# A change to a kernel

A Trainium2 kernel in raw Bass. Each change is traced through the code before it is run; then its result is given, and at the end why.

## The inputs

From the reference program:

~~~python
D_MODEL = 1024
BATCH = 1
SEQ = 2048
DEPTH = 2
N_MIXERS = 2
N_ATTN_LAYERS = (DEPTH + 1) // 2
N_REC_LAYERS = DEPTH // 2
HEAD_DIM = 64
N_HEADS = D_MODEL // HEAD_DIM
N_KV_HEADS = 2
GROUP = N_HEADS // N_KV_HEADS
ATTN_WIDTH = N_HEADS * HEAD_DIM
KV_WIDTH = N_KV_HEADS * HEAD_DIM
ATTN_IN = 2 * ATTN_WIDTH + 2 * KV_WIDTH
WINDOW = 128
ATTN_BLOCK = 128
ROPE_THETA = 500000.0
ROPE_DIM = HEAD_DIM // 4
REC_HEADS = 8
REC_KEY_DIM = 128
REC_VALUE_DIM = D_MODEL // REC_HEADS
FORGET_DIM = REC_HEADS * REC_KEY_DIM
REC_WIDTH = REC_HEADS * REC_VALUE_DIM
REC_IN = 2 * FORGET_DIM + 2 * REC_WIDTH
REC_CHUNK = 32
NORM_EPS = 1e-6
DEPTH_2 = 1
D_MIX = D_MODEL
GLA_HEADS = 4
GLA_DK = 64
GLA_DV = 128
GLA_KW = GLA_HEADS * GLA_DK
GLA_VW = GLA_HEADS * GLA_DV
GLA_GATE_RANK = 16
GLA_TAU = 16.0
GLA_CHUNK = 64
RWKV_HEAD = 64
RWKV_W = D_MIX - GLA_VW
RWKV_HEADS = RWKV_W // RWKV_HEAD
RWKV_DECAY_RANK = 64
RWKV_A_RANK = 64
RWKV_GN_EPS = 64e-5
GLA_IN = sum(GLA_SPLITS)
def setup_inputs(seed=0):
    out = dict(first_inputs(seed))
    for name, value in second_inputs(seed + 1).items():
        if name != "x":
            out[name + "_2"] = value
    return out
def setup_inputs(seed=0):
    import zlib
    import numpy as np
    out = dict(_drawn_inputs(seed))
    spreads = {}
    factors = {'attn_sinks': 5.612,
     'rec_gnorm_w': 3.957,
     'gla_gate_bias_2': 4.971,
     'gla_norm_w_2': 4.459,
     'rwkv_w_up_2': 4.257,
     'rwkv_a0_2': 6.77,
     'rwkv_k_k_2': 4.081,
     'rwkv_k_a_2': 3.382,
     'rwkv_ln_w_2': 4.76,
     'rwkv_ln_b_2': 22.312}
    for name, (base, spread) in spreads.items():
        noise = np.random.default_rng([zlib.crc32(name.encode()), seed]).standard_normal(out[name].shape)
        drawn = base * np.exp(spread * noise) if base else spread * noise
        out[name] = __import__('jax').numpy.asarray(drawn.astype(out[name].dtype))
    for name, factor in factors.items():
        out[name] = (out[name] * factor).astype(out[name].dtype)
    return out
~~~

## The kernel

This version passes the check below. Parts that the changes do not touch are left out, as marked.

~~~python
import itertools
from contextlib import ExitStack
import numpy as np
import concourse.bass as bass
from concourse import mybir
F32 = mybir.dt.float32
F32R = mybir.dt.float32r
I32 = mybir.dt.int32
I8 = mybir.dt.int8
ACT = mybir.ActivationFunctionType
ALU = mybir.AluOpType
AX = mybir.AxisListType
P = 128
# ... lines 14 to 17 left out
G = 512
# ... lines 19 to 50 left out
for _name, (_, _, _n) in VECTORS.items():
# ... lines 52 to 58 left out
def constant_tables():
# ... lines 60 to 72 left out
    phases = {
        "common": {"ident": (s == t), "head_ones": (s // HD == t // HD), "ones": np.ones((P, P))},
# ... lines 75 to 96 left out
def bc(ap, axis, n):
# ... lines 98 to 100 left out
    return a.broadcast_to(shape)
# ... lines 102 to 104 left out
    def did(self, name):
        assert self.names[(self.n - self.base) % len(self.names)] == name, (name, self.names)
        self.n += 1
        return self.sem, self.each
    def by(self, name, unit=0):
        assert unit >= 0, (name, unit)
        return self.sem, self.each * (self.base + unit * len(self.names) + self.names.index(name) + 1)
# ... lines 112 to 120 left out
        before = self.order[i - len(self.aps)] if i >= len(self.aps) else None
# ... lines 122 to 132 left out
    for _ in gen:
# ... lines 134 to 142 left out
def act(e, out, a, f, bias=0.0, scale=1.0, accum=None):
    if accum is None:
        return e.activation(out, a, f, bias=bias, scale=scale)
    return e.activation(out, a, f, bias=bias, scale=scale, accum_out=accum)
# ... lines 147 to 150 left out
class Core:
# ... lines 152 to 155 left out
        self.before, self.freed, self.ready, self.moved, self.last_store, self.banks_free, self.head = [], [], [], [], None, [], None
# ... lines 157 to 170 left out
        self.arena = sb("arena", self.arena_words)
# ... lines 172 to 176 left out
    def c(self, name, phase="common"):
        o, w = self.at[phase][name]
        return self.tables[phase][:, o:o + w]
# ... lines 180 to 190 left out
    def room_cut(self, words):
        at = self.used
        return self.room(words), self.arena_cut[:, at:at + words]
    def rooms(self, n, words):
        return [self.room(words) for _ in range(n)]
    def steps(self, name, *names, each=1):
        if name not in self.known:
            self.known[name] = Steps(self.ctx.enter_context(self.nc.semaphore(name)), names, each)
        s = self.known[name]
        s.names, s.base = names, s.n
        if s not in self.every:
            self.every.append(s)
        return s
# ... lines 204 to 206 left out
        self.before = [s.end() for s in self.every if s.n and s not in kept]
# ... lines 208 to 214 left out
    def ln(self, out, a, bias=0.0, scale=1.0):
        if self.table != "ln":
            self.act.preload_act_table_set("natural_log_exp_and_others")
            self.table = "ln"
# ... lines 219 to 229 left out
def norm_steps(k):
    s = {"act": k.steps("norm_squares", "sq"), "dve": k.steps("norm_scale", "mean", "scaled"),
# ... lines 232 to 236 left out
    b, before = banks.take(f"h{half}", tile)
# ... lines 238 to 249 left out
def attention(k):
# ... lines 251 to 262 left out
    w_at = [k.room_cut(2 * 2 * WB) for _ in range(WN)]
# ... lines 264 to 284 left out
    prob, probT = k.rooms(2, QUAD * 2 * P), k.rooms(2, QUAD * 2 * P)
    stat = k.rooms(3, 6 * QUAD)
    th, ub = k.rooms(2, G), k.rooms(2, G)
# ... lines 288 to 392 left out
    def on_sp():
# ... lines 394 to 403 left out
        row = lambda out, src: sp.dma_start(out, src.unsqueeze(0).broadcast_to([P, src.shape[0]]))
# ... lines 405 to 517 left out
    def on_act():
        def rounded(n):
            if n < NG * PAIRS:
                a.wait_ge(*w_got[n % WN].by("in", n // WN))
                act(a, w_hi[n % WN], raw[n % WN], ACT.Copy).then_inc(*w_a.did("hi"))
        def na(t):
# ... lines 524 to 526 left out
            act(a, h_at(t), x_at(t), ACT.Square, accum=st[:, 4 * (t % 4):4 * (t % 4) + 1]).then_inc(*N["act"].did("sq"))
        def cut(g, c):
# ... lines 529 to 532 left out
            act(a, h_hi[g][:, c, :], k.hT[:, c, cols(g)], ACT.Copy).then_inc(*h_a.did("hi"))
# ... lines 534 to 561 left out
        def prep(t):
            for half in range(2):
# ... lines 564 to 566 left out
                act(a, qT[:, half * 512:(half + 1) * 512], banks.at(f"q{half}", t), ACT.Copy).then_inc(*Qa.did(f"q{half}"))
            kv = banks.at("k", t)[:, 0:2 * P].rearrange("p (g t) -> p g t", g=2)
            a.wait_ge(*Qpe.by("k", t))
            act(a, k_pair[t % 2][:, :, 1, :], kv, ACT.Copy)
            act(a, k_pair[(t + 1) % 2][:, :, 0, :], kv, ACT.Copy).then_inc(*Qa.did("k"))
        def scores(u):
            mx, ng, rs, se, dn, rc = stats(u)
            lo = view(u)[3]
            a.wait_ge(*s_v.by("ng", u))
            for h in range(QUAD):
                e = act(a, prob4(u)[:, h, lo:], prob4(u)[:, h, lo:], ACT.Exp, bias=ng[:, h:h + 1], accum=rs[:, h:h + 1])
# ... lines 578 to 580 left out
        def turn(u):
            for s in range(0 if u >= 4 else 1, 2):
# ... lines 583 to 588 left out
                act(a, probT4(u)[:, s], banks.at(f"t{s}", u).rearrange("p (h q) -> p h q", h=QUAD),
                    ACT.Copy).then_inc(*(t1_a if s else t0_a).did("t"))
        in_turn(na=na, lead=lead, cut=cut, fill=fill, angles=angles, prep=prep, scores=scores, turn=turn)
    def on_pool():
# ... lines 593 to 596 left out
        def rest(n):
            if n < NG * PAIRS:
                pool.wait_ge(*w_a.by("hi", n))
                for c in range(2):
                    ins = pool.tensor_tensor(w_lo[n % WN][:, c, :], raw[n % WN][:, c, :], w_hi[n % WN][:, c, :], ALU.subtract)
# ... lines 602 to 611 left out
    def on_dve():
# ... lines 613 to 644 left out
        def na(t):
            s0 = 4 * (t % 4)
            v.wait_ge(*N["act"].by("sq", t))
# ... lines 648 to 653 left out
        def cut(g, c):
            v.wait_ge(*h_a.by("hi", KC * g + c))
            v.tensor_tensor(k.hT_cut[:, c, cols(g)], k.hT[:, c, cols(g)], h_hi[g][:, c, :], ALU.subtract).then_inc(*h_v.did("lo"))
# ... lines 657 to 694 left out
        def rope(t):
# ... lines 696 to 703 left out
            cq, sq = bc(bc(csv[:, t, :], 1, 8), 1, 2), bc(bc(snv[:, t, :], 1, 8), 1, 2)
            v.wait_ge(*r_v.by("b", of_rows * (t // 4) + of_rows - 1))
            for i in range(2):
                v.tensor_tensor(qa[i], q2[i], cq, ALU.mult)
                v.tensor_tensor(qa[2 + i], q2[i], sq, ALU.mult)
# ... lines 709 to 712 left out
            v.tensor_tensor(k2[0], ka[0], ka[3], ALU.subtract)
            v.tensor_tensor(k2[1], ka[1], ka[2], ALU.add)
            v.tensor_tensor(q2[0], qa[0], qa[3], ALU.subtract)
# ... lines 716 to 721 left out
        def divide(u):
            mx, ng, rs, se, dn, rc = stats(u)
            lo = view(u)[3]
            v.wait_ge(*s_a.by("sink", u))
            v.tensor_tensor(dn, rs, se, ALU.add).then_inc(*d_v.did("sum"))
# ... lines 727 to 748 left out
        def scores(u):
            mx, ng, rs, se, dn, rc = stats(u)
# ... lines 751 to 767 left out
            v.tensor_tensor(se, sinks[:, h0:h0 + QUAD], mx, ALU.subtract).then_inc(*s_v.did("se"))
# ... lines 769 to 783 left out
def finish_layer(k, x_in, x_out, w_out, bias, post_w, next_w, last_w, h_out=None, head=None):
# ... lines 785 to 788 left out
    pairs, pairs_cut = (x.rearrange("p (c s n) -> p c s n", c=KC, s=2) for x in k.room_cut(2 * KC * D))
# ... lines 790 to 793 left out
    x_at, y_at, junk, st = k.rooms(2, D), k.rooms(2, D), k.room(D), k.room(16)
# ... lines 795 to 839 left out
    def on_sp():
# ... lines 841 to 869 left out
        for name, at, src in rows:
            sp.dma_start(at, src.unsqueeze(0).broadcast_to([P, D])).then_inc(*r_got.did("in"))
# ... lines 872 to 903 left out
    def on_act():
        def cut(t):
            act(a, part(k.hT_cut, t), part(k.oT, t), ACT.Copy).then_inc(*c_a.did("hi"))
        def rest(t):
            s0, y, x = 8 * (t % 2), y_at[t % 2], x_at[t % 2]
            if y_a is not None:
                for n in range(2):
# ... lines 911 to 913 left out
                    act(a, y[:, n * 512:(n + 1) * 512], banks.at(f"m{n}", t), ACT.Copy).then_inc(*y_a.did(f"y{n}"))
# ... lines 915 to 921 left out
        def rounded(c):
            a.wait_ge(*w_got[c].by("in"))
            act(a, wo_hi[:, c, :], wo[:, c, :], ACT.Copy).then_inc(*w_a.did("hi"))
# ... lines 925 to 936 left out
    def on_pool():
        def cut(t):
            pool.wait_ge(*c_a.by("hi", t))
            pool.tensor_tensor(part(k.oT_cut, t), part(k.oT, t), part(k.hT_cut, t), ALU.subtract).then_inc(*c_p.did("lo"))
# ... lines 941 to 952 left out
    def on_dve():
        def mean(t, which):
            s0 = 8 * (t % 2) + 4 * which
            v.wait_ge(*s_a.by(f"sq{which}", t))
# ... lines 957 to 988 left out
        v.tensor_tensor(part(k.oT_cut, 0), part(k.oT, 0), part(k.hT_cut, 0), ALU.subtract).then_inc(*c_v.did("lo"))
        for n, c in enumerate(early + later):
# ... lines 991 to 993 left out
            v.tensor_tensor(wo_lo[:, c, :], wo[:, c, :], wo_hi[:, c, :], ALU.subtract).then_inc(*w_v.did("lo"))
# ... lines 995 to 1011 left out
class RecurrenceHead:
# ... lines 1013 to 1016 left out
        self.rounded = {i: k.steps(f"wr{i}_rounded", "hi") for i, _ in self.order}
        self.rest = {i: k.steps(f"wr{i}_rest", "lo") for i, _ in self.order}
# ... lines 1019 to 1023 left out
        self.lo = {i: column(k.oT_cut, 2 * n) for n, (i, _) in enumerate(self.order)}
        self.hi = {i: column(k.oT_cut, 2 * n + 1) for n, (i, _) in enumerate(self.order)}
# ... lines 1026 to 1032 left out
    def on_act(self, t):
        a = self.k.act
        if t in (7, 8):
            i = self.order[t - 7][0]
            a.wait_ge(*self.got[i].by("in"))
            act(a, self.hi[i], self.raw[i], ACT.Copy).then_inc(*self.rounded[i].did("hi"))
        if t == 12:
            a.wait_ge(*self.rows_of(3))
            a.wait_ge(*self.products_of(11))
        if t in (12, 13):
            for c in range(4 * (t - 12), 4 * (t - 11)):
                act(a, self.h_hi[:, c, :], self.h[:, c, :], ACT.Copy).then_inc(*self.h_a.did("hi"))
    def on_pool(self, t):
        pool = self.k.pool
        if 8 <= t < 12:
            i = self.order[(t - 8) // 2][0]
            if t % 2 == 0:
                pool.wait_ge(*self.rounded[i].by("hi"))
            for quarter in (2 * (t % 2), 2 * (t % 2) + 1):
                c = slice(2 * quarter, 2 * quarter + 2)
                ins = pool.tensor_tensor(self.lo[i][:, c, :], self.raw[i][:, c, :], self.hi[i][:, c, :], ALU.subtract)
            if t % 2:
                ins.then_inc(*self.rest[i].did("lo"))
    def on_dve(self, t):
        v = self.k.dve
        for c in {12: (0, 1), 13: (2, 3, 4), 14: (5, 6, 7)}.get(t, ()):
            v.wait_ge(*self.h_a.by("hi", c))
            v.tensor_tensor(self.h_lo[:, c, :], self.h[:, c, :], self.h_hi[:, c, :], ALU.subtract).then_inc(*self.h_v.did("lo"))
    def on_pe(self, t, last_use):
        pe = self.k.pe
        if t < NT - 1:
            return
        for n, (i, name) in enumerate(self.order):
            pe.wait_ge(*last_use(n))
            pe.wait_ge(*self.rest[i].by("lo"))
            for c in range(KC):
                if n == 0:
                    pe.wait_ge(*self.h_v.by("lo", c))
                ins = product(pe, self.k.bank[n], (self.hi[i][:, c, :], self.lo[i][:, c, :]),
                              (self.h_hi[:, c, :], self.h_lo[:, c, :]), start=(c == 0), stop=(c == KC - 1))
            ins.then_inc(*self.products.did(name))
def recurrence(k):
    freed, head, banks_free = k.freed, k.head, k.banks_free
    early = [i for i, _ in head.order]
    k.phase(head.kept)
    nc, pe, a, v, pool, sp = k.nc, k.pe, k.act, k.dve, k.pool, k.sp
    w_in = k.ins["rec_w_in"][0]
    heads = D // RK
    w_at = [k.room_cut(2 * KC * RK) for _ in range(4)]
    raw = [x[0].rearrange("p (s c n) -> p s c n", s=2, c=KC)[:, 0] for x in w_at]
# ... lines 1083 to 1089 stand in the diff
    k.tables["recurrence"] = k.room(w)
    width = LEVELS * G // 2
    sel, sel_at = k.room(width // 4).bitcast(I8), k.oT[:, 0:4, G:G + width // 4]
    kept = k.room(heads * RK)
    lb = k.room(8 * KC)
    l0, l1, lm, bb, ab, nb = (lb[:, i * KC:(i + 1) * KC] for i in range(6))
    gn = k.room(1)
    fb, kb = Banks(k.bank[0:4]), Banks(k.bank[4:8])
    visits = [(half, h) for half in range(2) for h in range(heads)]
    UN = 2 * len(visits)
    unit = lambda u: (visits[u // 2][1], 2 * visits[u // 2][0] + u % 2)
    hi_of = lambda g: (k.oT_cut if g < NG // 2 else k.hT_cut)[:, :, ((g + NG // 2) % NG) * G:((g + NG // 2) % NG + 1) * G]
    cols = lambda g: slice(g * G, (g + 1) * G)
    view = lambda ap, H: ap.rearrange("p (n a i) -> p n a i", a=2, i=H)
    v4 = lambda ap: split_of(ap, 4)
    own = lambda make, at: [at[i] if i in at else make(i) for i in range(4)]
    w_got = own(lambda i: k.loads(f"wr{i}_loaded"), head.got)
    t_got, sel_got = k.loads("table_loaded"), k.loads("select_loaded")
    w_a = own(lambda i: k.steps(f"wr{i}_rounded", "hi"), head.rounded)
# ... lines 1109 to 1115 stand in the diff
    Fa = k.steps("front_scalar", "thf", "lg", "thq", "dx", "thz", "v")
# ... lines 1117 to 1125 stand in the diff
        s, name = at[kind]
        return s.by(name, u)
    def taken_back(kind, u):
        at = {"diag": (Bv, "diag"), "vt": (Ba, "vt"), "kt": (Bv, "kt"), "ds": (Bv, "st3"), "o": (Bv, "on"), "norm": (Ba, "ln")}
        s, name = at[kind] if kind in at else (Bv, kind)
        return s.by(name, u)
    def in_turn(front, back):
        run(front(0))
        for u in range(UN):
            merge((front(u + 1) if u + 1 < UN else None, 33), (back(u), 28))
    pieces = ((1, "f"), (0, "q"), (3, "z"), (2, "v"))
    name_of = dict(pieces)
    def turns(u):
        return unit(u + 1)[1] if u + 1 < UN and unit(u + 1)[0] == 0 else None
# ... lines 1140 to 1145 stand in the diff
                sp.wait_ge(*Fpe.by(name_of[i], 2 * visit - 1))
            h = visits[visit][1]
            sp.dma_start(raw[i], k.columns_of(w_in, i * D + h * RK, RK)).then_inc(*w_got[i].did("in"))
        for done in freed:
            sp.wait_ge(*done)
        for i, _ in pieces:
            if i not in early:
                load(i, 0)
        k.before.append(k.last_store())
        k.settle(sp)
        sp.dma_start(k.tables["recurrence"], k.ins["table"][:, o:o + w]).then_inc(*t_got.did("in"))
        sp.dma_start(sel_at, k.ins["select"].rearrange("p (a n) -> p a n", a=4)).then_inc(*sel_got.did("in"))
        for visit in range(1, len(visits)):
            for i, _ in pieces:
                load(i, visit)
    def on_pe():
        def project(i, name, u):
            h, g = unit(u)
            hi, lo = (head.hi[i], head.lo[i]) if u < 2 and i in early else (w_hi[i], w_lo[i])
            b, before = fb.take(name, u)
            if u % 2 == 0:
                pe.wait_ge(*w_p[i].by("lo", u // 2))
            if before is not None:
                pe.wait_ge(*taken_front(*before))
            for c in range(KC):
                if h == 0 and i == 1:
                    pe.wait_ge(*h_v.by("lo", g * KC + c))
                ins = product(pe, b, (hi[:, c, :], lo[:, c, :]), (hi_of(g)[:, c, :], k.hT_cut[:, c, cols(g)]),
                              start=(c == 0), stop=(c == KC - 1))
                if c == KC - 1:
                    ins.then_inc(*Fpe.did(name))
                yield
        def front(u):
            for i, name in pieces:
                if u or i not in early:
                    yield from project(i, name, u)
            if u == 0:
                pe.wait_ge(*banks_free[1])
        def back(u):
            h, g = unit(u)
            q, kk, vv = q_at[u % 2], k_at[u % 2], v_at[u % 2]
            yield
            b, before = kb.take("diag", u)
# ... lines 1189 to 1194 left out
            ins.then_inc(*Bpe.did("diag"))
            yield
            b, before = kb.take("vt", u)
# ... lines 1198 to 1203 left out
            ins.then_inc(*Bpe.did("vt"))
            yield
            for l in range(LEVELS):
# ... lines 1207 to 1210 left out
                e = e0_at if l == 0 else e_of(u, l - 1)
# ... lines 1212 to 1219 left out
                S = P if H == CH else LOW
                for i in range(G // W):
                    first, t0 = i * W % P, i * W
                    ins = pe.matmul(b[first:first + S, t0 // 2:(t0 + W) // 2], e[:, t0:t0 + S], view(e[:, t0:t0 + W], H)[:, :, 1, :],
                                    start=True, stop=True)
                ins.then_inc(*Bpe.did(f"l{l}"))
                if l in (2, 5):
                    for _ in range(3):
                        yield
            yield
            b, before = kb.take("kt", u)
            pe.wait_ge(*Bv.by("dk", u))
            if before is not None:
                pe.wait_ge(*taken_back(*before))
            for j in range(4):
                sl = slice(j * P, (j + 1) * P)
                ins = pe.transpose(b[:, sl], d_of(u, 6)[:, sl], k.c("ident"))
            ins.then_inc(*Bpe.did("kt"))
            for _ in range(4):
                yield
            b, before = kb.take("ds", u)
            pe.wait_ge(*Bv.by("kt", u))
            pe.wait_ge(*Ba.by("vt", u))
            if before is not None:
                pe.wait_ge(*taken_back(*before))
            for j in range(4):
                sl = slice(j * P, (j + 1) * P)
                ins = pe.matmul(b[:, sl], kt_at[:, sl], vv[:, sl], start=True, stop=True)
            ins.then_inc(*Bpe.did("ds"))
            for _ in range(3):
                yield
            b, before = kb.take("o", u)
            pe.wait_ge(*Bv.by("s6", u))
            if before is not None:
                pe.wait_ge(*taken_back(*before))
            for j in range(4):
                sl = slice(j * P, (j + 1) * P)
                old = old_state(u, j)
                ins = pe.matmul(b[:, sl], vv[:, sl], sc_at[:, sl], start=True, stop=old is None)
                if old is not None:
                    if j:
                        pe.wait_ge(*Bv.by(f"st{j - 1}", u))
                    ins = pe.matmul(b[:, sl], old, qt_at[:, sl], start=False, stop=True)
# ... lines 1263 to 1276 stand in the diff
    places = {}
    def place_states():
        i = 0
        for u in range(UN):
            h, g = unit(u)
            for j in range(4):
                if j == 3 and g == NG // 2 - 1:
                    places[u, j] = kept[:, h * RK:(h + 1) * RK]
                else:
                    places[u, j] = state[i % 5]
                    i += 1
    def old_state(u, j):
        h, g = unit(u)
        if j:
            return places[u, j - 1]
        if g == 0:
            return None
        return kept[:, h * RK:(h + 1) * RK] if g == NG // 2 else places[u - 1, 3]
    def on_act():
        def split(i, visit):
            a.wait_ge(*w_got[i].by("in", visit))
            act(a, w_hi[i], raw[i], ACT.Copy).then_inc(*w_a[i].did("hi"))
        def round_h(g, c, after=None):
            if after is not None:
                a.wait_ge(*Fpe.by("v", after))
            act(a, hi_of(g)[:, c, :], k.hT[:, c, cols(g)], ACT.Copy).then_inc(*h_a.did("hi"))
        def front(u):
            h, g = unit(u)
            visit = u // 2
            for t in range(33):
                if t == 1 and u % 2 == 0 and u:
                    split(3, visit)
                if t == 8:
                    a.wait_ge(*Fpe.by("f", u))
                    if u:
                        a.wait_ge(*Fv.by("b", u - 1))
                    else:
                        a.wait_ge(*set_v.by("ab"))
                    k.tanh(tf_at, fb.at("f", u), scale=0.5).then_inc(*Fa.did("thf"))
                    a.wait_ge(*Fa.by("thf", u))
                    k.ln(lg_at, tf_at, bias=ab[:, h:h + 1], scale=bb[:, h:h + 1]).then_inc(*Fa.did("lg"))
                if t == 16:
                    a.wait_ge(*Fpe.by("q", u))
# ... lines 1320 to 1324 left out
                if t == 17 and u % 2 and u + 1 < UN:
                    split(1, visit + 1)
                if t == 23:
                    a.wait_ge(*Fp.by("d", u))
                    act(a, e0_at, e0_at, ACT.Exp).then_inc(*Fa.did("dx"))
                if t == 24:
                    a.wait_ge(*Fpe.by("z", u))
                    if u:
                        a.wait_ge(*Bpe.by("vt", u - 1))
                    k.tanh(th(u, 1), fb.at("z", u), scale=0.5).then_inc(*Fa.did("thz"))
                if t == 25 and u % 2 and u + 1 < UN:
                    split(0, visit + 1)
                if 25 <= t and turns(u) is not None:
                    round_h(turns(u), t - 25, u - 1 if u else None)
                yield
            a.wait_ge(*Fv.by("q", u))
            a.wait_ge(*Fpe.by("v", u))
            act(a, th(u, 2), fb.at("v", u), ACT.Copy).then_inc(*Fa.did("v"))
        def level(u, l):
            a.wait_ge(*Bp.by(f"d{l}", u))
            act(a, d_of(u, l - 1), d_of(u, l - 1), ACT.Exp).then_inc(*Ba.did(f"dx{l}"))
        def back(u):
            h, g = unit(u)
            level(u, 1)
            yield
            yield
            yield
            for l in range(LEVELS):
                if l + 2 < LEVELS:
                    level(u, l + 2)
                    yield
                    if l == 0:
                        a.wait_ge(*Bpe.by("vt", u))
                        act(a, v_at[u % 2], kb.at("vt", u), ACT.Copy).then_inc(*Ba.did("vt"))
                elif l + 2 == LEVELS:
                    if u:
                        a.wait_ge(*Bv.by("st3", u - 1))
                    act(a, eb_at, b_at[u % 2], ACT.Exp).then_inc(*Ba.did("eb"))
                    a.wait_ge(*Bp.by("dk", u))
                    act(a, d_of(u, 6), d_of(u, 6), ACT.Exp).then_inc(*Ba.did("dk"))
                    yield
                yield
            for _ in range(9):
# ... lines 1368 to 1384 stand in the diff
        act(a, l1, l1, ACT.Exp).then_inc(*set_a.did("l1"))
        in_turn(front, back)
    def on_pool():
        def split(i, visit, quarter):
            c = slice(2 * quarter, 2 * quarter + 2)
            if quarter == 0:
                pool.wait_ge(*w_a[i].by("hi", visit))
            ins = pool.tensor_tensor(w_lo[i][:, c, :], raw[i][:, c, :], w_hi[i][:, c, :], ALU.subtract)
            if quarter == 3:
                ins.then_inc(*w_p[i].did("lo"))
        def differences(u, l, d):
            H = 1 << l
            b4, d4 = view(b_at[u % 2], H), view(d, H)
            ref = bc(b4[:, :, 0, H - 1], 2, H)
            pool.tensor_tensor(d4[:, :, 0, :], ref, b4[:, :, 0, :], ALU.subtract)
            return pool.tensor_tensor(d4[:, :, 1, :], b4[:, :, 1, :], ref, ALU.subtract)
        def front(u):
            visit = u // 2
            for t in range(33):
                if u % 2 == 0 and u:
                    if t in (2, 5, 8, 11):
                        split(3, visit, (t - 2) // 3)
                    if 18 <= t < 22:
                        split(2, visit, t - 18)
                if u % 2 and u + 1 < UN:
                    if 18 <= t < 22:
                        split(1, visit + 1, t - 18)
                    if 26 <= t < 30:
                        split(0, visit + 1, t - 26)
                if t == 22:
                    pool.wait_ge(*Fv.by("b", u))
                    if u:
                        pool.wait_ge(*Bpe.by("l0", u - 1))
                    differences(u, 0, e0_at).then_inc(*Fp.did("d"))
                yield
        def level(u, l):
            if l == 1 and u:
                pool.wait_ge(*Bv.by("e2_6", u - 1))
            if l == 2 and u:
                pool.wait_ge(*Bpe.by("kt", u - 1))
            if l == 3 and u:
                pool.wait_ge(*Bv.by("on", u - 1))
            if l >= 4:
                pool.wait_ge(*Bv.by(f"e2_{l - 3}", u))
            differences(u, l, d_of(u, l - 1)).then_inc(*Bp.did(f"d{l}"))
        def back(u):
# ... lines 1431 to 1434 left out
            for l in range(LEVELS):
# ... lines 1436 to 1438 left out
                elif l + 2 == LEVELS:
                    b = b_at[u % 2]
                    pool.wait_ge(*Bv.by("e2_4", u))
                    pool.tensor_tensor(v4(d_of(u, 6)), bc(v4(b)[:, :, P - 1], 2, P), v4(b), ALU.subtract).then_inc(*Bp.did("dk"))
# ... lines 1443 to 1446 left out
        for i, _ in pieces:
# ... lines 1448 to 1452 left out
    def on_dve():
        def rest_h(g, c):
            v.wait_ge(*h_a.by("hi", g * KC + c))
            v.tensor_tensor(k.hT_cut[:, c, cols(g)], k.hT[:, c, cols(g)], hi_of(g)[:, c, :],
                            ALU.subtract).then_inc(*h_v.did("lo"))
        def front(u):
            h, g = unit(u)
            q, kk, b, z = q_at[u % 2], k_at[u % 2], b_at[u % 2], z_at[u % 2]
            for t in range(33):
# ... lines 1462 to 1469 left out
                if t == 25:
                    v.wait_ge(*Fa.by("dx", u))
# ... lines 1472 to 1482 left out
            v.tensor_tensor(e4[:, :, 0, :], d4[:, :, 0, :], view(k_at[u % 2], H)[:, :, 0, :], ALU.mult).then_inc(*s.did(first))
            v.tensor_tensor(e4[:, :, 1, :], d4[:, :, 1, :], view(q_at[u % 2], H)[:, :, 1, :], ALU.mult).then_inc(*s.did(second))
        def level(u, l):
            v.wait_ge(*Ba.by(f"dx{l}", u))
            halves(u, l, e_of(u, l - 1), d_of(u, l - 1), Bv, f"e1_{l}", f"e2_{l}")
        def back(u):
            h, g = unit(u)
            q, kk, b, z = q_at[u % 2], k_at[u % 2], b_at[u % 2], z_at[u % 2]
            level(u, 1)
            yield
            v.wait_ge(*Bpe.by("diag", u))
            v.tensor_tensor(v4(sc_at), v4(kb.at("diag", u)), bc(k.c("ident"), 1, 4), ALU.mult).then_inc(*Bv.did("diag"))
            yield
            yield
            for l in range(LEVELS):
                H = 1 << l
                if l + 2 < LEVELS:
                    level(u, l + 2)
                    yield
                elif l + 2 == LEVELS:
                    d = d_of(u, 6)
                    v.wait_ge(*Ba.by("eb", u))
                    v.tensor_tensor(qt_at, q, eb_at, ALU.mult).then_inc(*Bv.did("qt"))
                    v.wait_ge(*Ba.by("dk", u))
                    v.tensor_tensor(d, d, kk, ALU.mult).then_inc(*Bv.did("dk"))
                    yield
                v.wait_ge(*Bpe.by(f"l{l}", u))
                v.wait_ge(*Bv.by(f"s{l - 1}" if l else "diag", u))
                v.copy_predicated(out=view(sc_at, H)[:, :, 1, :],
                                  mask=sel[:, l * G // 2:(l + 1) * G // 2].rearrange("p (n i) -> p n i", i=H),
                                  data=kb.at(f"s{l}", u)[:, 0:G // 2].rearrange("p (n i) -> p n i", i=H)).then_inc(*Bv.did(f"s{l}"))
                yield
            v.wait_ge(*Bpe.by("kt", u))
            v.tensor_copy(kt_at, kb.at("kt", u)).then_inc(*Bv.did("kt"))
            for _ in range(4):
                yield
            bs = kb.at("ds", u)
            v.wait_ge(*Bpe.by("ds", u))
            for j in range(4):
                sl, old, new = slice(j * P, (j + 1) * P), old_state(u, j), places[u, j]
                if j:
                    v.wait_ge(*Bv.by(f"st{j - 1}", u))
                if old is None:
# ... lines 1526 to 1532 stand in the diff
            v.wait_ge(*Bv.by("on", u))
            if u == 0:
                v.wait_ge(*Fpe.by("q", 1))
            stt(v, k.oT[:, h, cols(g)], e_of(u, 6), gn, z, ALU.mult, ALU.mult).then_inc(*Bv.did("out"))
            yield
        k.settle(v)
        v.wait_ge(*t_got.by("in"))
        v.wait_ge(*sel_got.by("in"))
        v.tensor_copy(sel.rearrange("p (a n) -> p a n", a=4), sel_at).then_inc(*set_v.did("sel"))
        v.tensor_copy(l0, k.cols("lb0")).then_inc(*set_v.did("lb0"))
        v.tensor_copy(l1, k.cols("lb1")).then_inc(*set_v.did("lb1"))
        v.tensor_copy(gn, k.cols("rec_gn")).then_inc(*set_v.did("gn"))
        v.wait_ge(*set_v.by("gn"))
        ts(v, gn, gn, 0.5, ALU.mult).then_inc(*set_v.did("half"))
        v.tensor_tensor(lm, l0, l1, ALU.max).then_inc(*set_v.did("max"))
        v.wait_ge(*set_v.by("max"))
        v.tensor_tensor(l0, l0, lm, ALU.subtract).then_inc(*set_v.did("x0"))
        v.tensor_tensor(l1, l1, lm, ALU.subtract).then_inc(*set_v.did("x1"))
        v.wait_ge(*set_a.by("l1"))
        v.tensor_tensor(lm, l0, l1, ALU.add).then_inc(*set_v.did("sum"))
        v.wait_ge(*set_v.by("sum"))
        v.reciprocal(lm, lm).then_inc(*set_v.did("rc"))
        v.wait_ge(*set_v.by("rc"))
        v.tensor_tensor(l1, l1, lm, ALU.mult).then_inc(*set_v.did("share"))
        v.wait_ge(*set_v.by("share"))
        ts(v, bb, l1, -0.5, ALU.mult, 0.5, ALU.add).then_inc(*set_v.did("bb"))
        v.wait_ge(*set_v.by("bb"))
        ts(v, nb, bb, -1.0, ALU.mult).then_inc(*set_v.did("nb"))
        ts(v, ab, l1, 1e-7, ALU.max).then_inc(*set_v.did("least"))
        v.wait_ge(*set_v.by("least"))
        v.tensor_tensor(ab, ab, bb, ALU.add).then_inc(*set_v.did("ab"))
        in_turn(front, back)
    place_states()
    on_sp()
    on_pe()
    on_act()
    on_pool()
    on_dve()
    k.freed = [(i, Fpe.by(name, UN - 1)) for i, name in pieces]
    k.ready = [Fpe.by("v", UN - 2), Bv.by("out", UN // 2 - 1)]
def gla(k):
    freed = k.freed
    k.phase()
    nc, pe, a, v, pool, sp = k.nc, k.pe, k.act, k.dve, k.pool, k.sp
    w_in = k.ins["w_in_2"][0]
    fb, kb = Banks(k.bank[0:3]), Banks(k.bank[3:8])
    wide = k.room_cut(4 * KC * P)
    w_at = [k.room_cut(2 * KC * P) for _ in range(3)]
# ... lines 1581 to 1592 left out
    q_at, eb_at, v_at = (k.rooms(2, n) for n in (G, G, 2 * G))
    ki_at, ks_at, kt_at, sc_at, s_at = k.room(G), k.room(G), k.room(G), k.rooms(2, G), k.room(8 * P)
    n_at, kept = k.rooms(2, G), k.rooms(2, P)
# ... lines 1596 to 1621 left out
    Fa = k.steps("gla_front_scalar", "abs", "ex", "lp", "eb", "en", "v0", "es", "v1", "th0", "th1")
    Fv = k.steps("gla_front_vector", "low", "gate", "b", "ki", "ks", "q", "z0", "z1")
    Fp = k.steps("gla_front_pool", "es")
    Bpe = k.steps("gla_back_products", "kt", "s", "d", "o", "n0", "n1")
    Ba = k.steps("gla_back_scalar", "kt", "sq0", "sq1", "ln0", "rs0", "ln1", "rs1")
    Bv = k.steps("gla_back_vector", "s0", "s1", "st0", *(f"st{i}" for i in range(1, 9)), "on0", "out0", "on1", "out1")
# ... lines 1628 to 1633 left out
    def taken_back(kind, u):
        at = {"kt": (Ba, "kt"), "s0": (Bv, "s0"), "s1": (Bv, "s1"), "d0": (Bv, "st8"), "d1": (Bv, "st8"),
              "o0": (Bv, "on0"), "o1": (Bv, "on1"), "n0": (Ba, "ln0"), "n1": (Ba, "ln1")}
# ... lines 1637 to 1686 left out
    def on_pe():
# ... lines 1688 to 1751 left out
        def back(u):
            g, p = units[u]
            yield
            b = back_bank("kt", u)
# ... lines 1756 to 1758 left out
            ins.then_inc(*Bpe.did("kt"))
# ... lines 1760 to 1765 left out
            ins.then_inc(*Bpe.did("s"))
            yield
            b2 = [back_bank(f"d{h}", u) for h in range(2)]
            pe.wait_ge(*Ba.by("kt", u))
# ... lines 1770 to 1776 left out
            ins.then_inc(*Bpe.did("d"))
# ... lines 1778 to 1794 left out
            ins.then_inc(*Bpe.did("o"))
            yield
            yield
            for h in range(2):
                b = back_bank(f"n{h}", u)
                pe.wait_ge(*Ba.by(f"sq{h}", u))
                pe.matmul(b, k.c("ones"), n_at[h], start=True, stop=True).then_inc(*Bpe.did(f"n{h}"))
# ... lines 1802 to 1804 left out
    def on_act():
        def split(n):
            if n < BN:
# ... lines 1808 to 1810 left out
                act(a, w_hi[n % 3], raw[n % 3], ACT.Copy).then_inc(*w_a.did("hi"))
# ... lines 1812 to 1818 left out
        def wide_split(u):
# ... lines 1820 to 1824 left out
            act(a, v_hi, v_raw, ACT.Copy).then_inc(*wv_a.did("hi"))
        def round_h(g, c):
            if g in (1, 2):
                a.wait_ge(*Fpe.by("z1" if c == KC - 1 else f"z1_{c}", 2 * g - 1))
            act(a, hi_of(g, c), k.hT[:, c, cols_of(g)], ACT.Copy).then_inc(*h_a.did("hi"))
# ... lines 1830 to 1833 left out
        def low_kept(g):
# ... lines 1835 to 1837 left out
            act(a, low, fb.at("low", g), ACT.Copy).then_inc(*l_a.did("low"))
        def front(u):
            g, p = units[u]
            def gate():
# ... lines 1842 to 1848 left out
                k.ln(t1, t1, bias=1.0).then_inc(*Fa.did("lp"))
            def decays():
# ... lines 1851 to 1853 left out
                act(a, eb_at[u % 2], b_at, ACT.Exp, scale=1.0 / 16).then_inc(*Fa.did("eb"))
# ... lines 1855 to 1862 left out
            for n in range(2):
# ... lines 1864 to 1870 left out
                if u >= 2 and n == 0:
                    a.wait_ge(*Bpe.by("o", u - 2))
                act(a, vvv(u)[:, 2 * n:2 * n + 2, :], fb.at(f"v{n}", u).rearrange("p (u n) -> p u n", u=2),
                    ACT.Copy).then_inc(*Fa.did(f"v{n}"))
# ... lines 1875 to 1892 left out
        def back(u):
            yield
            a.wait_ge(*Bpe.by("kt", u))
            act(a, kt_at, kb.at("kt", u), ACT.Copy).then_inc(*Ba.did("kt"))
            for _ in range(4 + units[u][1]):
                yield
            a.wait_ge(*Bpe.by("o", u))
            for h in range(2):
                if u:
                    a.wait_ge(*Bv.by(f"out{h}", u - 1))
                act(a, n_at[h], kb.at(f"o{h}", u), ACT.Square).then_inc(*Ba.did(f"sq{h}"))
            yield
            yield
            for h in range(2):
                a.wait_ge(*Bpe.by(f"n{h}", u))
                k.ln(n_at[h], kb.at(f"n{h}", u), bias=k.eps_col(EPS), scale=1.0 / P).then_inc(*Ba.did(f"ln{h}"))
                a.wait_ge(*Ba.by(f"ln{h}", u))
                act(a, n_at[h], n_at[h], ACT.Exp, scale=-0.5).then_inc(*Ba.did(f"rs{h}"))
# ... lines 1911 to 1918 left out
    def on_pool():
        def split(n):
            if n < BN:
                pool.wait_ge(*w_a.by("hi", n))
                for c in range(0, KC, 2):
                    ins = pool.tensor_tensor(w_lo[n % 3][:, c:c + 2, :], raw[n % 3][:, c:c + 2, :], w_hi[n % 3][:, c:c + 2, :], ALU.subtract)
# ... lines 1925 to 1932 left out
        def wide_split(u, chunks):
# ... lines 1934 to 1936 left out
            for c in chunks:
                pool.tensor_tensor(v_lo[:, c, :], v_raw[:, c, :], v_hi[:, c, :], ALU.subtract).then_inc(*wv_p.did(f"lo{c}"))
        def front(u):
            yield
            for i in range(16):
                if i == 5:
# ... lines 1943 to 1945 left out
                    pool.tensor_tensor(c8(es), bc(c8(b_at)[:, :, CH - 1], 2, CH), c8(b_at), ALU.subtract).then_inc(*Fp.did("es"))
# ... lines 1947 to 1958 left out
    def on_dve():
# ... lines 1960 to 1962 left out
        def rest_h(g, c):
            v.wait_ge(*h_a.by("hi", g * KC + c))
            v.tensor_tensor(lo_of(g, c), k.hT[:, c, cols_of(g)], hi_of(g, c), ALU.subtract).then_inc(*h_v.did("lo"))
# ... lines 1966 to 1970 left out
        def front(u):
# ... lines 1972 to 1975 left out
            def sums():
                v.wait_ge(*Fa.by("lp", u))
                v.wait_ge(*Fv.by("low", u))
                v.tensor_tensor(t2, t2, t1, ALU.subtract).then_inc(*Fv.did("gate"))
# ... lines 1980 to 1993 left out
            if u:
                v.wait_ge(*Bpe.by("s", u - 1))
# ... lines 1996 to 1999 left out
            if u >= 2:
                v.wait_ge(*Bpe.by("o", u - 2))
# ... lines 2002 to 2014 left out
        def back(u):
# ... lines 2016 to 2018 left out
            v.wait_ge(*Bpe.by("s", u))
            if u:
                v.wait_ge(*Bpe.by("o", u - 1))
# ... lines 2022 to 2027 left out
            v.tensor_copy(s3[:, 0, :], first).then_inc(*Bv.did("st0"))
            v.wait_ge(*Bpe.by("d", u))
# ... lines 2030 to 2035 left out
            for h in range(2):
                yield
                v.wait_ge(*Ba.by(f"rs{h}", u))
                v.tensor_tensor(n_at[h], kb.at(f"o{h}", u), n_at[h], ALU.mult).then_inc(*Bv.did(f"on{h}"))
                v.wait_ge(*Bv.by(f"on{h}", u))
# ... lines 2041 to 2065 left out
def delta_rule(k, h_saved):
# ... lines 2067 to 2079 left out
    rooms = lambda n, words: [room(words) for _ in range(n)]
    w_at = [k.room_cut(2 * KC * P) for _ in range(3)]
# ... lines 2082 to 2091 left out
    ends, left = rooms(4, 8), room(16)
    kept, ring = rooms(4, CH), rooms(8, CH)
    sh = room(G + 1)
    kf, r_at, gl, av, kat, tz = (room(G) for _ in range(6))
    vf_at = rooms(2, G)
    b_at, sq, kk_at, rk_at, tt, eb, en = (room(G) for _ in range(7))
    ar_at, beta, kappa, bon_at = rooms(2, 2 * G), room(G), room(G), rooms(3, G)
    SW = G // 2
    tm_at, rh_at, m_at, xz_at = rooms(2, 3 * SW), rooms(2, 2 * SW), rooms(2, 4 * SW), rooms(2, 2 * SW)
    t1_at, wu_at = rooms(2, SW), room(2 * SW)
    gt_at, bu_at, rp_at, yi_at = (rooms(2, SW) for _ in range(4))
# ... lines 2103 to 2136 left out
    Fa = k.steps("d_front_scalar", "k0", "k1", "k2", "w0", "a0", "gl", "kat", "av", "sq", "r0", "r1", "r2", "ln", "rs",
                 "al", "eb", "en", "end", "v0", "v1", "v2", "z")
# ... lines 2139 to 2147 left out
    Ca = k.steps("d_carry_scalar", "sq", "ln", "rs")
    Cv = k.steps("d_carry_vector", "s0", "s1", "s2", "s3", "y", "mu", "yn", "ylw", "ybn", "out")
    def taken(kind, n):
        at = {"w": (g_v, "w"), "w0": (Fa, "w0"), "a0": (Fa, "a0"), "z": (Fv, "z"), "r": (Fv, "r"), "k": (Fv, "k"), "v": (Fv, "v"),
# ... lines 2152 to 2156 left out
              "c": (Cv, "s3"), "y": (Cv, "y"), "mean": (Cv, "mu"), "var": (Ca, "ln")}
# ... lines 2158 to 2208 left out
    def on_pe():
# ... lines 2210 to 2216 left out
        def block(kind, g, p, steps, mid={}):
# ... lines 2218 to 2232 left out
        def front(i):
# ... lines 2234 to 2249 left out
            def squares():
                b = bank(cb, "ss", u)
                pe.wait_ge(*Fa.by("sq", u))
                mm(b, k.c("head_ones"), sq, start=True, stop=True).then_inc(*Fpe.did("ss"))
# ... lines 2254 to 2368 left out
        def carry(s):
# ... lines 2370 to 2394 left out
            pe.wait_ge(*Ca.by("sq", s))
# ... lines 2396 to 2398 left out
    def on_act():
        def split(n):
            if n < len(blocks):
# ... lines 2402 to 2404 left out
                act(a, w_hi[n % 3], raw[n % 3], ACT.Copy).then_inc(*w_a.did("hi"))
# ... lines 2406 to 2413 left out
        def round_h(g, c):
# ... lines 2415 to 2418 left out
            act(a, hi_of(g, c), k.hT[:, c, cols_of(g)], ACT.Copy).then_inc(*h_a.did("hi"))
# ... lines 2420 to 2423 left out
        def shifted(kind, b, slot, j, steps, tag, before, after):
            if before is not None:
                a.wait_ge(*before)
            act(a, sh[:, 0:1], left[:, slot:slot + 1], ACT.Copy).then_inc(*steps.did(f"{tag}0"))
# ... lines 2428 to 2431 left out
        def front(i):
# ... lines 2433 to 2441 left out
            def roots():
                a.wait_ge(*Fv.by("max", u))
                k.ln(sq, sq).then_inc(*Fa.did("ln"))
                a.wait_ge(*Fa.by("ln", u))
                act(a, sq, sq, ACT.Exp, bias=k.eps_col(NINE_LN2), scale=-0.5).then_inc(*Fa.did("rs"))
            def decays():
# ... lines 2448 to 2451 left out
                act(a, eb, b_at, ACT.Exp).then_inc(*Fa.did("eb"))
# ... lines 2453 to 2455 left out
                a.wait_ge(*Fa.by("eb", u))
                act(a, ends[u % 4], eb.rearrange("p (n t) -> p n t", t=CH)[:, :, CH - 1], ACT.Copy).then_inc(*Fa.did("end"))
            if i % 2 == 0:
# ... lines 2459 to 2472 left out
                act(a, gl, gl, ACT.Copy, bias=-c_ln, scale=-c_ln).then_inc(*Fa.did("gl"))
# ... lines 2474 to 2476 left out
                act(a, av, av, ACT.Copy, bias=0.5, scale=0.5).then_inc(*Fa.did("av"))
                a.wait_ge(*Fv.by("k", u))
                act(a, sq, kf, ACT.Square, scale=col("kk", p)).then_inc(*Fa.did("sq"))
# ... lines 2480 to 2490 left out
        def scores(s):
# ... lines 2492 to 2494 left out
            act(a, rh4(s)[:, :, :, 0:64], sb.at("tr0", s)[:, 0:SW].rearrange("p (j h t) -> p j h t", j=2, h=2), ACT.Copy).then_inc(*Sa.did("a"))
            act(a, tm_at[s % 2][:, 0:SW], sb.at("tr0", s)[:, SW:2 * SW], ACT.Copy).then_inc(*Sa.did("be"))
            act(a, tm_at[s % 2][:, SW:3 * SW], sb.at("tr1", s), ACT.Copy).then_inc(*Sa.did("kv"))
            yield
        def solve(s):
            a.wait_ge(*Vpe.by("lk", s))
            act(a, rh4(s)[:, :, :, 64:128], sb.at("lk", s)[:, 0:SW].rearrange("p (j h t) -> p j h t", j=2, h=2), ACT.Copy).then_inc(*Va.did("lk"))
# ... lines 2502 to 2504 left out
            act(a, wu_at, sb.at("wu", s), ACT.Copy).then_inc(*Va.did("wu"))
# ... lines 2506 to 2510 left out
            for c in range(2):
                act(a, jct(yi_at[s % 2])[:, :, c], sb.at(f"ry{c}", s)[:, P:2 * P].rearrange("p (j t) -> p j t", j=2),
                    ACT.Copy).then_inc(*Va.did(f"yi{c}"))
            yield
        def carry(s):
# ... lines 2516 to 2518 left out
            act(a, sq_at, y_at, ACT.Square).then_inc(*Ca.did("sq"))
            yield
            a.wait_ge(*Cpe.by("var", s))
            k.ln(sq_at, cb.at("var", s)[:, 0:SW], bias=k.eps_col(GN_EPS), scale=1.0 / HD).then_inc(*Ca.did("ln"))
            a.wait_ge(*Ca.by("ln", s))
            act(a, sq_at, sq_at, ACT.Exp, scale=-0.5).then_inc(*Ca.did("rs"))
# ... lines 2525 to 2532 left out
    def on_pool():
        def split(n):
            if n < len(blocks):
                pool.wait_ge(*w_a.by("hi", n))
                for c in range(0, KC, 2):
                    ins = pool.tensor_tensor(w_lo[n % 3][:, c:c + 2, :], raw[n % 3][:, c:c + 2, :], w_hi[n % 3][:, c:c + 2, :], ALU.subtract)
# ... lines 2539 to 2547 left out
        def front(i):
            u = i // 2
            g, p = groups[u]
            def before_decay():
# ... lines 2552 to 2554 left out
                pool.tensor_tensor(tt, b_at, gl, ALU.subtract).then_inc(*Fp.did("t"))
# ... lines 2556 to 2573 left out
    def on_dve():
        def rest_h(g, c):
# ... lines 2576 to 2578 left out
            v.tensor_tensor(lo_of(g, c), k.hT[:, c, cols_of(g)], hi_of(g, c), ALU.subtract).then_inc(*h_v.did("lo"))
# ... lines 2580 to 2590 left out
        def front(i):
# ... lines 2592 to 2604 left out
            def most():
                v.wait_ge(*Fpe.by("ss", u))
                ts(v, sq, cb.at("ss", u), 1e-24, ALU.max, 2.0 ** 18, ALU.mult).then_inc(*Fv.did("max"))
            def unit_keys():
                v.wait_ge(*Fa.by("rs", u))
                v.wait_ge(*Fv.by("r", u))
                stt(v, kk_at, kf, col("kk", p), sq, ALU.mult, ALU.mult).then_inc(*Fv.did("kk"))
                stt(v, rk_at, r_at, col("rk", p), kat, ALU.mult, ALU.mult).then_inc(*Fv.did("rkp"))
            def reads():
# ... lines 2614 to 2617 left out
                v.wait_ge(*Fa.by("eb", u))
                for c in range(2):
                    v.tensor_tensor(swapped(ar[1], 1 - c), swapped(r_at, c), swapped(eb, c), ALU.mult).then_inc(*Fv.did(f"rho{c}"))
# ... lines 2621 to 2631 left out
            if i % 2 == 0:
# ... lines 2633 to 2639 left out
                if u:
                    v.wait_ge(*Fa.by("sq", u - 1))
# ... lines 2642 to 2703 left out
        def carry(s):
# ... lines 2705 to 2718 left out
            v.wait_ge(*Ca.by("rs", s))
# ... lines 2720 to 2792 left out
~~~

## The check

Each version is built for the chip and then run in the instruction-level simulator with its race detector on. The run must end, and the outputs must be finite and agree with the reference within bounds. A version can fail by a data race, a semaphore race, a deadlock, NaN or inf, wrong values, a read of memory that it has not written, or a refusal by the build. The simulator fills memory that was never written with NaN and refuses most reads of bytes that still belong to an earlier tile.

## Change 1, to the kernel above

~~~diff
--- before.py
+++ after.py
@@ -1083,7 +1083,10 @@
     w_lo, w_hi = ([x[1].rearrange("p (s c n) -> p s c n", s=2, c=KC)[:, s] for x in w_at] for s in range(2))
     q_at, k_at, b_at, z_at, v_at, th_at = (k.rooms(2, G) for _ in range(6))
     tf_at, lg_at = k.room(G), k.room(G)
-    d_at, e_at = k.rooms(3, G), k.rooms(3, G)
+    d_two, e_two = [k.room_cut(G) for _ in range(3)], [k.room_cut(G) for _ in range(3)]
+    d_at, d_cut, e_at, e_cut = ([x[i] for x in two] for two in (d_two, e_two) for i in range(2))
+    ones_1 = k.room_cut(2)[1]
+    ones_cut = ones_1[:, 0:1].broadcast_to([P, P])
     sc_at, eb_at, qt_at, kt_at, e0_at = (k.room(G) for _ in range(5))
     state = k.rooms(5, RK)
     o, w = k.spans["recurrence"]
@@ -1109,7 +1112,7 @@
     w_p = own(lambda i: k.steps(f"wr{i}_rest", "lo"), head.rest)
     h_a, h_v = head.h_a, head.h_v
     set_v = k.steps("bounds_prepared", "sel", "lb0", "lb1", "gn", "half", "max", "x0", "x1", "sum", "rc", "share", "bb", "nb", "least", "ab")
-    set_a = k.steps("bounds_exp", "l0", "l1")
+    set_a = k.steps("bounds_exp", "ones", "l0", "l1")
     Fpe = head.products
     fb.take("f", 0)
     fb.take("q", 0)
@@ -1117,9 +1120,9 @@
     Fv = k.steps("front_vector", "k", "b", "q", "e1", "e2", "z")
     Fp = k.steps("front_pool", "d")
     Bpe = k.steps("back_products", "diag", "vt", *(f"l{l}" for l in range(LEVELS)), "kt", "ds", "o", "norm")
-    Ba = k.steps("back_scalar", "dx1", "dx2", "vt", *(f"dx{l}" for l in range(3, 7)), "eb", "dk", "sq", "ln", "rs")
+    Ba = k.steps("back_scalar", "dx1", "dx2", "vt", *(f"dx{l}" for l in range(3, 7)), "eb", "dk", "sq", "hi", "ln", "rs")
     Bv = k.steps("back_vector", "e1_1", "e2_1", "diag", *(x for l in range(5) for x in (f"e1_{l + 2}", f"e2_{l + 2}", f"s{l}")),
-                 "qt", "dk", "s5", "s6", "kt", "st0", "st1", "st2", "st3", "on", "out")
+                 "qt", "dk", "s5", "s6", "kt", "st0", "st1", "st2", "st3", "lo", "on", "out")
     Bp = k.steps("back_pool", *(f"d{l}" for l in range(1, 7)), "dk")
     def taken_front(kind, u):
         at = {"q": (Fv, "q"), "z": (Fv, "z"), "f": (Fa, "thf"), "v": (Fa, "v")}
@@ -1140,6 +1143,7 @@
     th = lambda u, i: th_at[(3 * u + i) % 2]
     d_of = lambda u, i: d_at[(8 * u + i) % 3]
     e_of = lambda u, i: e_at[(7 * u + i) % 3]
+    sq_hi, sq_lo = lambda u: d_cut[(8 * u + 7) % 3], lambda u: e_cut[(7 * u + 6) % 3]
     def on_sp():
         def load(i, visit):
             if visit:
@@ -1263,14 +1267,16 @@
                 if j == 1:
                     yield
             ins.then_inc(*Bpe.did("o"))
-            yield
-            yield
+            for _ in range(3):
+                yield
             b, before = kb.take("norm", u)
-            pe.wait_ge(*Ba.by("sq", u))
+            pe.wait_ge(*Bv.by("lo", u))
+            if u == 0:
+                pe.wait_ge(*set_a.by("ones"))
             if before is not None:
                 pe.wait_ge(*taken_back(*before))
-            pe.matmul(b, k.c("ones"), e_of(u, 6), start=True, stop=True).then_inc(*Bpe.did("norm"))
-            yield
+            pe.matmul(b, ones_cut, sq_hi(u), start=True, stop=False)
+            pe.matmul(b, ones_cut, sq_lo(u), start=False, stop=True).then_inc(*Bpe.did("norm"))
             yield
         pe.wait_ge(*banks_free[0])
         in_turn(front, back)
@@ -1368,17 +1374,19 @@
                 yield
             a.wait_ge(*Bpe.by("o", u))
             act(a, e_of(u, 6), kb.at("o", u), ACT.Square).then_inc(*Ba.did("sq"))
-            yield
-            yield
+            a.wait_ge(*Ba.by("sq", u))
+            act(a, sq_hi(u), e_of(u, 6), ACT.Copy).then_inc(*Ba.did("hi"))
+            for _ in range(3):
+                yield
             a.wait_ge(*Bpe.by("norm", u))
             k.ln(d_of(u, 7), kb.at("norm", u), bias=k.eps_col(4 * EPS), scale=1.0 / P).then_inc(*Ba.did("ln"))
             a.wait_ge(*Ba.by("ln", u))
             act(a, d_of(u, 7), d_of(u, 7), ACT.Exp, scale=-0.5).then_inc(*Ba.did("rs"))
-            yield
         for i, _ in pieces:
             if i not in early:
                 split(i, 0)
         k.settle(a)
+        act(a, ones_1, k.c("ones")[:, 0:2], ACT.Copy).then_inc(*set_a.did("ones"))
         a.wait_ge(*set_v.by("x0"))
         act(a, l0, l0, ACT.Exp).then_inc(*set_a.did("l0"))
         a.wait_ge(*set_v.by("x1"))
@@ -1526,7 +1534,11 @@
                     v.tensor_copy(new, bs[:, sl]).then_inc(*Bv.did(f"st{j}"))
                 else:
                     stt(v, new, old, eb_at[:, j * P + P - 1:j * P + P], bs[:, sl], ALU.mult, ALU.add).then_inc(*Bv.did(f"st{j}"))
-            for _ in range(7):
+            for _ in range(5):
+                yield
+            v.wait_ge(*Ba.by("hi", u))
+            v.tensor_tensor(sq_lo(u), e_of(u, 6), d_of(u, 7), ALU.subtract).then_inc(*Bv.did("lo"))
+            for _ in range(2):
                 yield
             v.wait_ge(*Ba.by("rs", u))
             v.tensor_tensor(e_of(u, 6), kb.at("o", u), d_of(u, 7), ALU.mult).then_inc(*Bv.did("on"))
~~~

### Trace

1. The hunks in order.
 - `d_at`, `e_at` become pairs of views, and `ones_1` (2 words) and `ones_cut` (a broadcast column) are added.
 - `set_a` gains "ones" in front.
 - `Ba` gains "hi" after "sq", and `Bv` gains "lo" after "st3".
 - `sq_hi` names `d_cut[(8u+7)%3]`, and `sq_lo` names `e_cut[(7u+6)%3]`.
 - PE: three yields, a wait on "lo", a wait on "ones" for u=0, and two matmuls into the norm bank.
 - ACT: a Copy to `sq_hi`, with ln and rs one yield later; a set-up Copy writes `ones_1`.
 - DVE: 7 yields become 5, a subtract, then 2.

2. Names and shapes. The comprehension walks `d_two` then `e_two` with i=0,1, giving d fp32, d cut, e fp32, e cut, which matches the four targets. `sq_hi, sq_lo = lambda u: ..., lambda u: ...` parses as two lambdas, since a lambda body ends at the comma. `room_cut` takes one `at` and returns both views of those words, so `d_cut[i]` and `d_at[i]` share bytes. Each is 512 words as before. The only growth is 2 words, 8 bytes per partition. `arena_words` is left out, so the total cannot be formed.

3. Step order against `did`. ACT emits "sq", "hi", "ln", "rs", matching `Ba`. DVE emits st0..st3, "lo", "on", "out", matching `Bv`. In set-up ACT emits "ones", "l0", "l1"; DVE's `set_a.by("l1")` now resolves to 3, by name. No printed wait uses a literal count.

4. Does `sq_hi` overwrite something live? For u=0, `d_of(0,7)` is slot 1, also `d_of(0,1)` and `d_of(0,4)`. The last earlier use is level 5, read by DVE under e1_5/e2_5. ACT waits `Bpe.by("o", u)`; before "o" PE waits `Bv.by("s6", u)`, whose count lies above e2_5. Those reads are over. `d_of(0,6)` is slot 0 and is not touched. For u=15, the slots are 127%3=1 and 124%3=1, the same relation.

5. Can the next unit write that slot too early? `d_of(u+1,2)` has index 8u+10, the same slot modulo 3. Pool's level 3 waits `Bv.by("on", u-1)` in its own numbering, hence on(u), which follows rs(u), norm(u) and lo(u). Level 1 goes to index 8u+8 and level 2 to 8u+9, both other slots. The earlier writing of the slot is covered at both ends.

6. The e side: index 7u+6, slot 0 for u=0, shared with `e_of(u,3)` and `e_of(u,0)`. PE read `e_of(u,3)` as level 4, before "o" in its queue, and the Trainium skill's TensorE page says matmuls start and complete in program order. Square waits "o". The next unit's `e_of(u+1,2)` is written by DVE at level 3, after DVE has waited rs(u); rs stands behind ln, norm and therefore the matmul read.

7. Chain inside a unit. ACT Square writes e, and ACT waits its own "sq" before the Copy reads it. DVE waits "hi", then writes `sq_lo` over the e bytes. Is that in-place write harmful? Input 0 and output coincide element by element, and ACT's read of e ended at "hi". PE waits "lo", which lies behind "hi", so both operands are written. Only the second matmul increments norm, and completion is in order. ACT's ln then overwrites d after norm, so DVE's read of d (before "lo") and PE's read are both done. DVE's "on" overwrites e after rs. Each link is closed.

8. Values. hi is the rounded square, lo is square minus hi, and both are summed against ones: ones·(hi+lo). The first has `start=True, stop=False` and the second `start=False, stop=True` over the same 512 columns, 2048 bytes, one bank. That is the accumulation rule of the Trainium skill's PSUM page. Scale 1/P and the bias are unchanged. 1.0 is exact in the rounded format.

9. `ones_1`: who writes it? ACT copies `k.c("ones")[:, 0:2]` after `k.settle(a)`, so the earlier phase's bytes are released. PE waits `set_a.by("ones")` at u=0, which covers later units. The broadcast reads column 0 with step 0 over 128 columns. The skill gives fast weight load a column step from -1,023 to 1,024, which contains 0, and 128 weight columns are within the array. Whether the builder has another objection to a step-0 stationary operand is not printed.

10. Yield counts. PE's tail: 2+2 before, 3+1 now. ACT: 2+1 before, 3+0 now. DVE: 7 before, 5+2 now. Totals stay the same. ACT's back has 3+10+2+1+9=25 yields before Square, then 3, so ln now runs after the 28th. Does `merge` still run it? ACT's front already has code behind its 33rd yield (the v Copy), so code behind the last yield must be run.

11. Does the later ln close a cycle? It may now come after ACT's front(u+1) tail, which waits `Fv.by("q", u+1)` and `Fpe.by("v", u+1)`. DVE waits rs(u) at its back step 27, about front t=32. In `Fv` q stands before e1, and the e0 halves are at t=25, so q(u+1) is issued before that rs wait. PE's v(u+1) ends around front step 32, beside norm(u) at back step 27. norm waits lo(u), DVE step 25 (1+2+10+2+1+4+5), which waits hi(u), ACT step 25, which waits o(u), PE step 24. None of these needs ln(u) or rs(u). The v bank's earlier user needs only `Fa` "v" of u. ACT's `round_h` steps, t=25 to 32, wait for v of the unit before. No cycle appears.

12. First and last units. At u=0 DVE set-up needs l1, which ACT issues after "ones"; nothing on ACT there waits for PE's norm. At u=15 there is no front(16), and back(15) runs o, hi, lo, norm, ln, rs, on in order.

13. PSUM reuse. The `kb.take` order is unchanged. The norm bank frees at Ba "ln", still its only reader. The o bank is read by Square and by "on" and frees at Bv "on". The later ln delays these but removes no wait.

14. Weighing. The riskiest new access is the early ACT write of `sq_hi` into the rotating d slot; `Bpe` "o" behind `Bv` "s6", and Pool's wait on "on", close it. What remains is builder acceptance of the broadcast weights and of 8 more bytes, with no printed line against either. The forecast is a pass.

Verdict before the run: it passes the check (chance of passing: 84 in 100).

### Result

The version read memory that it had not written, or went out of bounds.

~~~text
RuntimeError: Attempt to read data for sbuf tensor arena (id: 13) accessed memory that's potentially conflicting with
  - arena_cut_51 (line 175, 
~~~

## Trying a fix

The message, cut after "line 175,", says that a read through `arena` met bytes held by `arena_cut_51`, a tensor over the same words. `room_cut` returns both views. ACT writes `sq_hi(u)`, that is `d_cut[(8u+7)%3]`, and increments "hi". DVE waits for "hi", then subtracts `d_of(u, 7)`, that is `d_at[(8u+7)%3]`: the same words, read under the other tensor. For u=0 both are slot 1. The wait orders the access but does not change the owner. The change's subtract line set this off. The repair must read the rounded square through the view that wrote it, as `rest_h` and both `split` subtracts do. Other printed `d_of` and `e_of` reads follow full writes through `arena`; `ones_cut` and both matmuls use the cut view.

~~~diff
--- before.py
+++ after.py
@@ -1538,5 +1538,5 @@
                 yield
             v.wait_ge(*Ba.by("hi", u))
-            v.tensor_tensor(sq_lo(u), e_of(u, 6), d_of(u, 7), ALU.subtract).then_inc(*Bv.did("lo"))
+            v.tensor_tensor(sq_lo(u), e_of(u, 6), sq_hi(u), ALU.subtract).then_inc(*Bv.did("lo"))
             for _ in range(2):
                 yield
~~~

The subtract now reads the words under the tensor that last wrote them, and `e_of(u, 6)` was last written by Square through `arena`. Writing the cut view over the fp32 input in place has a precedent in `w_lo` over `raw`. Counts, waits and space stay as they were. The first fault may have hidden an objection to the step-0 stationary `ones_cut` or a fault in the later norm steps, but no printed line points to one. A pass is likely. Chance of passing: 87 in 100.

The patched version passed the check.

The run confirms that the subtract's operand was the refused read and that the step-0 `ones_cut` passes; the patched version was not run on a chip. Address, slot and waits are unchanged, so the patch quiets the check by meeting its rule; nothing is given up. The cause's "both `split` subtracts" miscounts: three printed Pool functions named `split` subtract. That `arena_cut` lies over the words of `arena` is taken from the message and from `room_cut`: its definition is among the lines left out.

## Why change 1 failed

By the message and the check's text, most reads under one tensor of bytes last written under another are refused. Before the change, `k.rooms` gave `d_at` and `e_at` only one view, so the case could not arise. On a chip an operand is a start address with steps and counts, as the Trainium skill's SBUF page says, so the failing read would likely return the same bytes; not run.

The trace in hindsight. Step 7 went wrong. It mentioned "DVE's read of d" but asked only about order and in-place overlap, not under which name those bytes had last been written. Step 2 had already noted that `d_cut[i]` and `d_at[i]` share bytes, and the check's text says that most reads of bytes belonging to an earlier tile are refused. Setting the Copy's output `sq_hi(u)` beside the subtract's input `d_of(u, 7)` would have shown the mismatch. The other new reads of these slots keep to one name: Square to Copy and to the subtract through `e_of`, the matmuls through `sq_hi` and `sq_lo`.

Step 14 then ranked the early write to the d slot as the riskiest access and missed this read. Its remaining doubts, the broadcast weights and 8 more bytes, did not stop the patched version. Step 12 is false in its last unit, apart from this failure. With the 8 heads of `REC_HEADS`, `visits` has 16 entries and `UN = 2 * len(visits)` is 32, so front(16) exists and the last unit is u=31. The order that step 12 gives for the last unit holds there.

To carry over. When a change adds a second tensor over the same bytes, list for every read the tensor through which those bytes were last written, as well as its address and wait. For most reads, a correct slot and semaphore do not satisfy this checker if the tensor differs. Another slice or arrangement of the same tensor is accepted: `differences` writes through `view(d, H)` and the Exp reads `d_of`.
